# A change to a kernel

A Trainium2 kernel in Tile. Each change is traced through the code before it is run; then its result is given, and at the end why.

## The inputs

From the reference program:

~~~python
D_MODEL = 1024
BATCH = 1
SEQ = 512
DEPTH = 1
GRID_W = 64
NA_WIDTH = D_MODEL // 2
NA_HEADS = 8
NA_HEAD_DIM = NA_WIDTH // NA_HEADS
WIN_ROWS_MAX = 8
WIN_COLS = 16
POOL_WIDTH = D_MODEL - NA_WIDTH
POOL_WINDOWS = (2, 4, 8, 16)
POOL_GROUPS = len(POOL_WINDOWS)
POOL_GROUP_DIM = POOL_WIDTH // POOL_GROUPS
MIX_WIDTH = NA_WIDTH + POOL_WIDTH
IN_WIDTH = 3 * NA_WIDTH + POOL_WIDTH
D_FF = -(-8 * D_MODEL // (3 * 256)) * 256
EPS = 1e-6
HEAD_DIM = 64
N_HEADS = 8
N_KV_HEADS = 2
GROUP = N_HEADS // N_KV_HEADS
WINDOW = 128
BLOCK = 128
ATTN_SCALE = HEAD_DIM ** -0.5
ATTN_WIDTH = N_HEADS * HEAD_DIM
KV_WIDTH = N_KV_HEADS * HEAD_DIM
CONV_GROUPS = 8
CONV_WIDTH = CONV_GROUPS * 64
CONV_K = 3
IN_WIDTH_2 = ATTN_WIDTH + 2 * KV_WIDTH + 3 * CONV_WIDTH + 2 * D_MODEL
D_FF_2 = 2816
FFN_CONV_K = 3
NORM_EPS = 1e-5
_drawn_inputs = setup_inputs
def setup_inputs(seed=0):
    out = dict(first_inputs(seed))
    for name, value in second_inputs(seed + 1).items():
        if name != "x":
            out[name + "_2"] = value
    return out
def setup_inputs(seed=0):
    import zlib
    import numpy as np
    out = dict(_drawn_inputs(seed))
    spreads = {}
    factors = {'norm1_g': 3.579,
     'q_norm_g': 8.0,
     'k_norm_g': 8.0,
     'rpb': 5.164,
     'pool_scale': 4.05,
     'norm2_g': 3.542,
     'mix_norm_2': 3.828,
     'b_in_2': 3.375,
     'sinks_2': 64.0,
     'ffn_norm_2': 23.24,
     'final_norm_2': 7.721}
    for name, (base, spread) in spreads.items():
        noise = np.random.default_rng([zlib.crc32(name.encode()), seed]).standard_normal(out[name].shape)
        drawn = base * np.exp(spread * noise) if base else spread * noise
        out[name] = __import__('jax').numpy.asarray(drawn.astype(out[name].dtype))
    for name, factor in factors.items():
        out[name] = (out[name] * factor).astype(out[name].dtype)
    return out
~~~

## The kernel

This version passes the check below. Parts that the changes do not touch are left out, as marked.

~~~python
from contextlib import ExitStack
import numpy as np
import concourse.bacc as bacc
import concourse.bass as bass
import concourse.tile as tile
from concourse import mybir
F32 = mybir.dt.float32
F32R = mybir.dt.float32r
AF = mybir.ActivationFunctionType
ALU = mybir.AluOpType
P = 128
T = 512
D = 1024
KT = D // P
FF = 2816
NF = FF // P
SLOT = 528
NSLOT = 79
FAR = 1.0e30
RAW_BUFS = 4
# ... lines 21 to 27 stand in the diff
IN_FLIGHT = 4
VCOLS = {}
_off = 0
for _name, _n in (
    ("g1", KT), ("g2", KT), ("gm", KT), ("gf", KT), ("psc", 4), ("qg", 1), ("kg", 1),
# ... lines 33 to 36 left out
NVEC = _off
# ... lines 38 to 46 left out
def pack_weights(i):
    chunks = []
    def pair(wa, wb, groups):
        for ks in groups:
            blk = np.zeros((P, 4, 2, P), np.float32)
            for n, k in enumerate(ks):
                blk[:, n, 0] = wa[k * P : (k + 1) * P]
                blk[:, n, 1] = wb[k * P : (k + 1) * P]
            chunks.append(blk.reshape(P, 1024))
# ... lines 56 to 77 left out
    kg = [range(a, min(a + 4, NF)) for a in range(0, NF, 4)]
# ... lines 79 to 115 left out
N_CHUNKS = 8 + 4 + 4 + 1 + 8 + 2 * NF + 24 + 34 + 8 + 8 + 2 * NF + NF
def pack_vectors(i):
# ... lines 118 to 128 left out
    parts = {
# ... lines 130 to 159 left out
class Plan:
# ... lines 161 to 163 left out
        self.free = dict.fromkeys(self.RATE, 4.0)
        self.done = {}
# ... lines 166 to 168 left out
    def now(self):
        return self.free["tensor"]
    def ready(self, ap):
        return self.done.get(ap.tensor.name, 0.0)
    def backlog(self, name):
        return self.free[name] - self.now()
    def note(self, name, op, args, kw):
        aps = [x for x in (*args, *kw.values()) if isinstance(x, bass.AP)]
# ... lines 177 to 191 left out
        self.free[name] = start + cost
        for x in (out, kw.get("accum_out")):
            if x is not None:
                self.done[x.tensor.name] = start + cost + 0.15
class Engine:
    def __init__(self, plan, name, engine):
        self.plan, self.name, self.engine = plan, name, engine
    def __getattr__(self, op):
        fn = getattr(self.engine, op)
# ... lines 201 to 206 stand in the diff
        self.tc, self.nc = tc, Plan(tc.nc)
        self.xT, self.wpk, self.rpbp, self.gfin, self.out = xT, wpk, rpbp, gfin, out
        self.pool = ctx.enter_context(tc.tile_pool(name="s", bufs=NSLOT))
        self.wp = ctx.enter_context(tc.tile_pool(name="w", bufs=HL_BUFS))
        self.cp = ctx.enter_context(tc.tile_pool(name="c", bufs=1))
        self.pp = ctx.enter_context(tc.tile_pool(name="ps", bufs=8, space=bass.MemoryType.PSUM))
        self.dp = ctx.enter_context(tc.tile_pool(name="d", bufs=1, space=bass.MemoryType.DRAM))
        self.vec_in, self.cst_in, self.sinks_in = vec, cst, sinks
        self.n = 0
        self.raws, self.parts = {}, {}
        self.loaded = self.split = self.used = 0
    def S(self, dt=F32, shape=(P, 512)):
        self.n += 1
        return self.pool.tile(list(shape), dt, tag="s", name=f"s{self.n}")
    def small(self, shape):
        self.n += 1
        return self.cp.tile(list(shape), F32, tag=f"t{shape[1]}", bufs=16, name=f"m{self.n}")
# ... lines 224 to 226 left out
    def v(self, name, j=0):
        o, n = VCOLS[name]
        return self.vec[:, o + j : o + j + 1]
    def chunk_cols(self, i):
        if i == 16:
            return 512
        d0 = 25 + 2 * NF
        if d0 <= i < d0 + 24 and (i - d0) % 6 == 5:
            return 512
        return 1024
    def load(self, upto):
        nc = self.nc
        while self.loaded <= min(upto, N_CHUNKS - 1):
            i = self.loaded
            n = self.chunk_cols(i)
            raw = self.wp.tile([P, 1024], F32, tag="raw", bufs=RAW_BUFS, name=f"raw{i}")
            nc.sync.dma_start(out=raw[:, :n], in_=self.wpk[i][:, :n])
            self.raws[i] = raw
            self.loaded += 1
    def split_cols(self, raw, hi, lo, c):
        self.nc.scalar.copy(hi[:, c], raw[:, c])
        self.nc.vector.tensor_tensor(out=lo[:, c], in0=raw[:, c], in1=hi[:, c].bitcast(F32), op=ALU.subtract)
    def hilo(self, i):
        hi = self.wp.tile([P, 1024], F32R, tag="wh", bufs=HL_BUFS, name=f"wh{i}")
# ... lines 251 to 267 stand in the diff
            if next(g, self) is self:
                self.bg.remove(g)
    def need(self, cond):
        while not cond():
            assert self.bg
            self.nc.free["tensor"] += 0.1
            self.tick()
    def until(self, *aps, margin=MARGIN):
        while any(self.nc.ready(x) + margin > self.nc.now() for x in aps):
# ... lines 277 to 298 stand in the diff
        self.nc.scalar.activation(hi, src, AF.Copy, scale=g)
        self.nc.vector.scalar_tensor_tensor(
# ... lines 301 to 332 stand in the diff
        nc.tensor.matmul(ps, lhsT=self.ones, rhs=lo, start=False, stop=True)
        r = yield from self.rsqrt(ps, 1.0 / D, eps)
        if tables:
            nc.scalar.preload_act_table_set(tables)
# ... lines 337 to 343 stand in the diff
            c = slice(n * step + col, n * step + col + P)
            self.need(lambda: xs[k] is not None)
            self.mm3(ps, (hi[:, c], lo[:, c]), xs[k], first and n == 0, last and n == len(ks) - 1)
            self.tick()
    def pair(self, xs, groups=((0, 1, 2, 3), (4, 5, 6, 7)), pss=None, first=True, last=True):
        if pss is None:
            pss = (self.PS(), self.PS())
        for gi, ks in enumerate(groups):
            part = self.chunk()
            for m in range(2):
                self.mms(pss[m], part, m * P, xs, ks, 256, first and gi == 0, last and gi == len(groups) - 1)
        return pss
    def setup(self):
        nc = self.nc
        self.vec = self.cp.tile([P, NVEC], F32, name="vec")
# ... lines 359 to 361 left out
        self.mask2 = self.cp.tile([P, 256], F32, name="mask2")
        self.sink = self.cp.tile([P, 8], F32, name="sink")
        nc.scalar.preload_act_table_set("natural_log_exp_and_others")
        self.scaled = self.cp.tile([P, 5], F32, name="scaled")
        warm = self.S(F32R)
        nc.gpsimd.memset(warm.bitcast(F32), 0.0)
        ps = self.PS()
        for _ in range(WARM):
            nc.tensor.matmul(ps, lhsT=warm[:, :P], rhs=warm, start=True, stop=True)
        ps = warm = None
        xs = [self.S() for _ in range(KT)]
        raw = self.wp.tile([P, 1024], F32, tag="raw", bufs=RAW_BUFS, name="raw0")
        for k in range(KT):
# ... lines 375 to 377 left out
            if k < 4:
                c = slice(256 * k, 256 * k + 256)
                nc.sync.dma_start(out=raw[:, c], in_=self.wpk[0][:, c])
            if k == 3:
                self.loaded = 1
                self.load(1)
            if k == 5:
                self.load(2)
        cst = self.S()
# ... lines 387 to 410 stand in the diff
            nc.gpsimd.tensor_scalar(out=self.scaled[:, 1:], in0=self.vec[:, o : o + 4], scalar1=-0.125,
                                    scalar2=None, op0=ALU.mult)
            nc.scalar.copy(self.ones, cst[:, :128])
            nc.scalar.copy(self.blk, cst[:, 128:256])
            self.start_rstd(self.v("eps6"))
# ... lines 416 to 422 stand in the diff
        tt = self.dp.tile([16, 122 * 32], F32, name="rpbt")
        nc.sync.dma_start(
            out=tt.rearrange("i (r j) -> r i j", j=32),
            in_=bass.AP(self.rpbp.tensor, 15, [[48, 122], [-1, 16], [1, 32]]),
        )
        mask = self.S()
        nc.sync.dma_start(out=mask, in_=self.cst_in[:, 384:896])
        yield
        def src(base, n):
# ... lines 432 to 441 left out
        def mask_in(tiles):
            done = []
# ... lines 444 to 460 left out
    def by_tile(x, edge):
        if edge:
            return bass.AP(x.tensor, x.offset, [x.ap[0], [56, 2], [1, 8], [64, 8]])
        return bass.AP(x.tensor, x.offset + 8, [x.ap[0], [16, 3], [1, 16], [64, 8]])
    @staticmethod
    def in_tiles(x, edge):
        if edge:
            return x[:, :P].rearrange("p (h i r) -> p h i r", h=2, r=8)
        return x[:, P:].rearrange("p (b i r) -> p b i r", b=3, r=8)
    def qk_norm(self, ps, g, tiled, done):
# ... lines 471 to 504 stand in the diff
        self.vt[t] = yield from self.v_tok(vT)
# ... lines 506 to 545 stand in the diff
        self.a_out = [None] * 4
        for kind, t in ORDER:
            pss = self.pair(xg)
            if kind == "qk":
                got = {}
                def done(which, t=t, got=got):
                    def put(x):
                        got[which] = x
# ... lines 554 to 565 stand in the diff
                self.bg.append(self.attn1())
# ... lines 567 to 584 stand in the diff
            for j in range(2):
                xs.append(self.S())
                nc.sync.dma_start(out=xs[j], in_=self.xT[:, 2 * m + j])
# ... lines 588 to 601 stand in the diff
        yield from self.until_pe(vT)
        ps = self.PS()
        for g in range(4):
            nc.tensor.transpose(ps[:, g * P : g * P + P], in_=vT[:, g * P : g * P + P], identity=self.ident)
        vT = None
        tiles = [(self.S(F32R, (P, 2, 192)), self.S(F32R, (P, 2, 192))) for _ in range(2)]
        for x in (*tiles[0], *tiles[1]):
# ... lines 609 to 621 stand in the diff
        c = slice(64 * e, 64 * e + P)
        return hi[:, g, c], lo[:, g, c]
# ... lines 624 to 638 stand in the diff
        grp = {0: ((0, 0), (3, 0)), 1: ((0, 1), (1, 0)), 2: ((1, 1), (2, 0)), 3: ((2, 1), (3, 1))}
        def head(x, e):
# ... lines 641 to 643 left out
        def ksel(x, b):
            return bass.AP(x.tensor, x.offset + max(16 * b - 16, 0),
                           [x.ap[0], [16 if b else 48, 2], [64, 8], [1, 16]])
        def item(t, b, pt):
            q, k = self.qk[t]
            self.bias_used = t
            s = self.S()
            s3 = s.rearrange("p (e k) -> p e k", e=2)
            mx = self.small([P, 2])
            bias = self.bias[t][1 if b else 0].rearrange("p (e k) -> p e k", e=2)
            pss = (self.PS(), self.PS())
            for e in range(2):
                lh = tuple(qsel(head(x, e), b) for x in q)
# ... lines 657 to 665 stand in the diff
            yield from self.softmax(s3, 256, mx)
            sv = s.rearrange("p (e h k) -> p e h k", e=2, h=2)
# ... lines 668 to 674 left out
        def gather(t, pt):
            ps = self.PS()
            pb = ps.rearrange("p (b q) -> p b q", b=4)
            sel = {0: pb[:, 0:2], 2: pb[:, 2:4], 1: pb[:, 1:3], 3: pb[:, 0:4:3]}
            n = 0
            for g in (0, 2, 1, 3):
                for e in range(2):
                    self.mm3(sel[g], self.v_lhs(self.vt[t][g], e),
                             tuple(x[:, e] for x in pt[g]), n == 0, n == 7)
                    n += 1
# ... lines 685 to 696 stand in the diff
            return self.qk[t] is not None and len(self.bias) > t and [x[1] for x in self.qk[t]]
        yield from self.attn_pipe(item, gather, ready, lambda t: self.vt[t])
    def pt_split(self, ps, pt, where):
        nc = self.nc
        pv = ps.rearrange("p (h e q) -> p h e q", h=2, e=2)
# ... lines 702 to 714 stand in the diff
        pts, left = {}, {}
# ... lines 716 to 718 left out
        def ok(aps):
            return aps and all(self.nc.ready(x) + PE_MARGIN <= self.nc.now() for x in aps)
        while items or live or pts:
            live = [g for g in live if g in self.bg]
            if (items and len(live) < IN_FLIGHT and ok(ready(items[0][0]))
                    and max(self.nc.backlog("vector"), self.nc.backlog("scalar")) < BACKLOG):
                g = run(*items.pop(0))
                next(g)
                self.bg.append(g)
                live.append(g)
            for t in list(pts):
                if left.get(t) == 0 and ok([x[1] for x in vready(t) or ()] and
# ... lines 731 to 737 stand in the diff
        nc = self.nc
        hid = [None] * NF
        self.start_rstd(self.v("eps6"), "silu_and_others")
# ... lines 741 to 766 stand in the diff
        xg = self.xg
        self.q2, self.k2, self.vt2 = [None] * 4, None, None
        self.a_out2 = [None] * 4
        self.gates, self.nsig = [None] * 16, 0
        nc.scalar.preload_act_table_set("natural_log_exp_and_others")
# ... lines 772 to 796 stand in the diff
                self.q2[t] = x
            return put
        def put_k(x):
            self.k2 = x
# ... lines 801 to 811 stand in the diff
        ps = self.pair(xg)
        self.bg += [split_bias(ps[0], self.v("b", 4), put_k), v_post(ps[1])]
        ps = self.pair(xg)
        self.bg += [split_bias(ps[0], self.scaled[:, 3:4], put_q(2), -0.125), split_bias(ps[1], self.scaled[:, 4:5], put_q(3), -0.125)]
# ... lines 816 to 878 stand in the diff
            part = self.chunk()
            pss = (self.PS(), self.PS())
            self.mms(pss[0], part, 0, self.a_out2, range(4), P, True, True)
# ... lines 882 to 903 stand in the diff
        def head(x, e):
            return x[64 * e : 64 * e + 64]
        def item(t, n, pt):
            q = self.q2[t]
            k = self.k2
            nk = 256 if n else 128
            k0 = (n - 1) * P if n else 0
            pss = (self.PS(), self.PS())
            for e in range(2):
                lh = tuple(head(x, e)[:, n * P : n * P + P] for x in q)
                rh = tuple(head(x, e)[:, k0 : k0 + nk] for x in k)
                self.mm3(pss[e][:, :nk], lh, rh, True, True)
            q = k = lh = rh = None
            s = self.S(shape=(P, 2, nk + 1))
# ... lines 918 to 927 stand in the diff
            yield from self.softmax(s, nk, mx)
# ... lines 929 to 950 left out
        def ready(t):
            return self.q2[t] is not None and self.k2 is not None and [self.q2[t][1], self.k2[1]]
        yield from self.attn_pipe(item, gather, ready, lambda t: self.vt2)
    def ffn2(self):
        nc = self.nc
        hid = [None] * NF
        self.ht = {}
        def table():
# ... lines 959 to 982 stand in the diff
            self.bg.append(post(f, self.pair(self.xg)))
            if 2 <= f < 10:
                h, tt = divmod(f - 2, 4)
                ps = self.PS()
                for n in range(4):
                    nc.tensor.transpose(ps[:, n * P : n * P + P],
                                        in_=self.x3[4 * h + n][:, tt * P : tt * P + P], identity=self.ident)
# ... lines 990 to 995 left out
        self.xg = self.x3 = ps = None
# ... lines 997 to 1030 left out
        def unit(ps, tt, k, part, h, n=full):
# ... lines 1032 to 1037 left out
        for h in range(2):
            cols = [(full,)] * 3 + [halves if h else (full,)]
            pss = [[self.PS() for _ in cols[tt]] for tt in range(4)]
# ... lines 1041 to 1062 left out
        self.bg = []
# ... lines 1064 to 1068 left out
def kernel(**inp):
# ... lines 1070 to 1085 left out
    aps = {
# ... lines 1087 to 1097 left out
~~~

## The check

Each version is built for the chip and then run in the instruction-level simulator with its race detector on. The run must end, and the outputs must be finite and agree with the reference within bounds. A version can fail by a data race, a semaphore race, a deadlock, NaN or inf, wrong values, a read of memory that it has not written, or a refusal by the build. The simulator fills memory that was never written with NaN and refuses most reads of bytes that still belong to an earlier tile. Tile gives a tile its slot at its first write; tiles of one tag take their slots in the order in which the code first writes them, while other ready work may be reordered; a deadlock over slots is found when the kernel is built.

## Change 1, to the kernel above

~~~diff
--- before.py
+++ after.py
@@ -21,7 +21,8 @@
 HL_BUFS = 3
 AHEAD_LOAD = 5
 AHEAD_SPLIT = 2
-MARGIN = 0.2
+MARGIN = 0.1
+QUEUE = {"vector": 1.2, "scalar": 1.2, "gpsimd": 1.2}
 PE_MARGIN = 1.0
 BACKLOG = 3.0
 WARM = 8
@@ -201,6 +202,7 @@
         def call(*args, **kw):
             fn(*args, **kw)
             self.plan.note(self.name, op, args, kw)
+        call.engine = self.name
         return call
 class Net:
     def __init__(self, ctx, tc, xT, wpk, vec, rpbp, cst, gfin, sinks, out):
@@ -251,17 +253,23 @@
         lo = self.wp.tile([P, 1024], F32R, tag="wl", bufs=HL_BUFS, name=f"wl{i}")
         self.parts[i] = (hi, lo)
         return hi, lo
-    def prep(self, upto):
-        while self.split <= min(upto, N_CHUNKS - 1):
+    def prep(self):
+        while self.split < N_CHUNKS:
             i = self.split
-            self.load(i)
-            self.split_cols(self.raws.pop(i), *self.hilo(i), slice(0, self.chunk_cols(i)))
+            while i > self.used + AHEAD_SPLIT:
+                yield
+            raw, (hi, lo) = self.raws.pop(i), self.hilo(i)
+            c = slice(0, self.chunk_cols(i))
+            yield from self.do(self.nc.scalar.copy, hi[:, c], raw[:, c])
+            yield from self.do(self.nc.vector.tensor_tensor, out=lo[:, c], in0=raw[:, c],
+                               in1=hi[:, c].bitcast(F32), op=ALU.subtract)
+            raw = hi = lo = None
             self.split += 1
+            self.load(i + RAW_BUFS)
     def chunk(self):
         i = self.used
+        self.need(lambda: self.split > i)
         self.used += 1
-        self.prep(i + AHEAD_SPLIT)
-        self.load(i + AHEAD_LOAD)
         return self.parts.pop(i)
     def tick(self):
         for g in list(self.bg):
@@ -277,22 +285,23 @@
             yield
     def until_pe(self, *aps):
         return self.until(*aps, margin=PE_MARGIN)
+    def do(self, fn, *args, **kw):
+        nc, name = self.nc, fn.engine
+        named = [x for k, x in kw.items() if k not in ("out", "accum_out")]
+        aps = [x for x in (*args[0 if "out" in kw else 1 :], *named) if isinstance(x, bass.AP)]
+        while (nc.backlog(name) > QUEUE[name]
+               or any(nc.ready(x) > max(nc.free[name], nc.now()) + MARGIN for x in aps)):
+            yield
+        fn(*args, **kw)
     def mm3(self, ps, a, b, start, stop):
         nc = self.nc
         nc.tensor.matmul(ps, lhsT=a[0], rhs=b[0], start=start, stop=False)
         nc.tensor.matmul(ps, lhsT=a[0], rhs=b[1], start=False, stop=False)
         nc.tensor.matmul(ps, lhsT=a[1], rhs=b[0], start=False, stop=stop)
-    def split_of(self, src, shape=(P, 512)):
-        hi, lo = self.S(F32R, shape), self.S(F32R, shape)
-        self.nc.scalar.copy(hi, src)
-        self.nc.vector.tensor_tensor(out=lo, in0=src, in1=hi.bitcast(F32), op=ALU.subtract)
-        return hi, lo
     def split_later(self, src):
         hi, lo = self.S(F32R), self.S(F32R)
-        yield from self.until(src)
-        self.nc.scalar.copy(hi, src)
-        yield from self.until(hi)
-        self.nc.vector.tensor_tensor(out=lo, in0=src, in1=hi.bitcast(F32), op=ALU.subtract)
+        yield from self.do(self.nc.scalar.copy, hi, src)
+        yield from self.do(self.nc.vector.tensor_tensor, out=lo, in0=src, in1=hi.bitcast(F32), op=ALU.subtract)
         return hi, lo
     def split_scaled(self, src, g):
         hi, lo = self.S(F32R), self.S(F32R)
@@ -301,32 +310,39 @@
             out=lo, in0=src, scalar=g, in1=hi.bitcast(F32), op0=ALU.mult, op1=ALU.subtract
         )
         return hi, lo
+    def scaled_later(self, src, g):
+        hi, lo = self.S(F32R), self.S(F32R)
+        yield from self.do(self.nc.scalar.activation, hi, src, AF.Copy, scale=g)
+        yield from self.do(self.nc.vector.scalar_tensor_tensor, out=lo, in0=src, scalar=g,
+                           in1=hi.bitcast(F32), op0=ALU.mult, op1=ALU.subtract)
+        return hi, lo
     def rsqrt(self, src, scale, eps):
         nc = self.nc
-        yield from self.until(src)
         v, r0, a = self.S(), self.S(), self.S()
-        nc.scalar.activation(v, src, AF.Identity, scale=scale, bias=eps)
-        nc.scalar.activation(r0, v, AF.Ln)
-        nc.scalar.activation(r0, r0, AF.Exp, scale=-0.5)
-        nc.scalar.activation(a, r0, AF.Square)
-        yield from self.until(a)
-        nc.vector.scalar_tensor_tensor(out=a, in0=a, scalar=-0.5, in1=v, op0=ALU.mult, op1=ALU.mult)
+        yield from self.do(nc.scalar.activation, v, src, AF.Identity, scale=scale, bias=eps)
+        yield from self.do(nc.scalar.activation, r0, v, AF.Ln)
+        yield from self.do(nc.scalar.activation, r0, r0, AF.Exp, scale=-0.5)
+        yield from self.do(nc.scalar.activation, a, r0, AF.Square)
+        yield from self.do(nc.vector.scalar_tensor_tensor, out=a, in0=a, scalar=-0.5, in1=v, op0=ALU.mult,
+                           op1=ALU.mult)
         r = self.S()
-        nc.vector.scalar_tensor_tensor(out=r, in0=a, scalar=1.5, in1=r0, op0=ALU.add, op1=ALU.mult)
+        yield from self.do(nc.vector.scalar_tensor_tensor, out=r, in0=a, scalar=1.5, in1=r0, op0=ALU.add,
+                           op1=ALU.mult)
         return r
-    def ss_add(self, acc, x, adder=None):
-        nc = self.nc
+    def ss_add(self, x, adder, n):
         sq = self.S()
-        nc.scalar.activation(sq, x, AF.Square)
-        if acc is None:
-            return sq
-        (adder or nc.gpsimd).tensor_tensor(out=sq, in0=sq, in1=acc, op=ALU.add)
-        return sq
+        yield from self.do(self.nc.scalar.activation, sq, x, AF.Square)
+        if self.accs[n] is not None:
+            yield from self.do(adder.tensor_tensor, out=sq, in0=sq, in1=self.accs[n], op=ALU.add)
+        self.accs[n] = sq
+        self.nacc += 1
     def rstd_of(self, eps, tables=None):
         nc = self.nc
         self.rstd = None
-        acc, self.acc = self.acc, None
-        hi, lo = yield from self.split_later(acc)
+        while self.nacc < KT:
+            yield
+        hi, lo = yield from self.split_later(self.accs[0])
+        self.accs = None
         yield from self.until_pe(lo)
         ps = self.PS()
         nc.tensor.matmul(ps, lhsT=self.ones, rhs=hi, start=True, stop=False)
@@ -337,7 +353,7 @@
         self.rstd = r
     def start_rstd(self, eps, tables=None):
         self.rstd = None
-        self.bg.insert(0, self.rstd_of(eps, tables))
+        self.bg.insert(1, self.rstd_of(eps, tables))
     def mms(self, ps, part, col, xs, ks, step, first, last):
         hi, lo = part
         for n, k in enumerate(ks):
@@ -387,24 +403,23 @@
         nc.sync.dma_start(out=cst[:, :256], in_=self.cst_in[:, 128:384])
         nc.sync.dma_start(out=self.ident, in_=self.cst_in[:, :128])
         self.load(3)
-        parts = self.hilo(0)
+        parts = [self.hilo(i) for i in range(2)]
         xg = []
         for k in range(KT):
             xg.append(self.split_scaled(xs[k], self.v("g1", k)))
             if k < 4:
-                self.split_cols(raw, *parts, slice(256 * k, 256 * k + 256))
+                self.split_cols(raw, *parts[0], slice(256 * k, 256 * k + 256))
             if k == 4:
-                self.split = 1
-                self.prep(1)
+                self.split_cols(self.raws.pop(1), *parts[1], slice(0, 1024))
+                self.split = 2
+                self.load(4)
         def late():
-            accs = [None, None]
+            self.accs, self.nacc = [None, None], 0
             for k in range(KT):
-                accs[k % 2] = self.ss_add(accs[k % 2], xs[k], nc.vector if k % 2 else nc.gpsimd)
-                if k % 2:
-                    for _ in range(3):
-                        yield
-            self.acc = accs[0]
-            nc.vector.tensor_tensor(out=self.acc, in0=self.acc, in1=accs[1], op=ALU.add)
+                yield from self.ss_add(xs[k], nc.vector if k % 2 else nc.gpsimd, k % 2)
+            acc = self.accs
+            yield from self.do(nc.vector.tensor_tensor, out=acc[0], in0=acc[0], in1=acc[1], op=ALU.add)
+            acc = None
             o = VCOLS["b"][0]
             nc.gpsimd.tensor_scalar(out=self.scaled[:, :1], in0=self.v("qg"), scalar1=-0.125, scalar2=None,
                                     op0=ALU.mult)
@@ -416,7 +431,7 @@
             nc.sync.dma_start(out=self.mask2, in_=self.cst_in[:, 896:1152])
             nc.sync.dma_start(out=self.sink, in_=self.sinks_in.partition_broadcast(P))
             nc.gpsimd.tensor_scalar(out=self.sink, in0=self.sink, scalar1=-1.0, scalar2=None, op0=ALU.mult)
-        self.bg.append(late())
+        self.bg += [self.prep(), late()]
         return xg
     def bias_tiles(self):
         nc = self.nc
@@ -471,34 +486,32 @@
         nc = self.nc
         while self.rstd is None:
             yield
-        yield from self.until(ps, self.rstd)
         raw, sq = self.S(), self.S()
         if tiled:
             for e in (0, 1):
-                nc.vector.tensor_tensor(out=self.in_tiles(raw, e), in0=self.by_tile(ps, e),
-                                        in1=self.by_tile(self.rstd, e), op=ALU.mult)
+                yield from self.do(nc.vector.tensor_tensor, out=self.in_tiles(raw, e), in0=self.by_tile(ps, e),
+                                   in1=self.by_tile(self.rstd, e), op=ALU.mult)
         else:
-            nc.vector.tensor_tensor(out=raw, in0=ps, in1=self.rstd, op=ALU.mult)
+            yield from self.do(nc.vector.tensor_tensor, out=raw, in0=ps, in1=self.rstd, op=ALU.mult)
         ps = None
-        yield from self.until(raw)
-        nc.scalar.activation(sq, raw, AF.Square)
+        yield from self.do(nc.scalar.activation, sq, raw, AF.Square)
         hi, lo = self.S(F32R), self.S(F32R)
-        nc.scalar.copy(hi, sq)
-        nc.gpsimd.tensor_tensor(out=lo, in0=sq, in1=hi.bitcast(F32), op=ALU.subtract)
+        yield from self.do(nc.scalar.copy, hi, sq)
+        yield from self.do(nc.gpsimd.tensor_tensor, out=lo, in0=sq, in1=hi.bitcast(F32), op=ALU.subtract)
         yield from self.until_pe(lo)
         s = self.PS()
         nc.tensor.matmul(s, lhsT=self.blk, rhs=hi, start=True, stop=False)
         nc.tensor.matmul(s, lhsT=self.blk, rhs=lo, start=False, stop=True)
         r = yield from self.rsqrt(s, 1.0 / 64, self.v("eps6"))
-        nc.vector.scalar_tensor_tensor(out=raw, in0=raw, scalar=g, in1=r, op0=ALU.mult, op1=ALU.mult)
+        yield from self.do(nc.vector.scalar_tensor_tensor, out=raw, in0=raw, scalar=g, in1=r, op0=ALU.mult,
+                           op1=ALU.mult)
         done((yield from self.split_later(raw)))
     def v_tail(self, t, ps):
         while self.rstd is None:
             yield
-        yield from self.until(ps, self.rstd)
         vT = self.S()
-        self.nc.vector.tensor_tensor(
-            out=vT.rearrange("p (g r c) -> p g r c", g=4, r=8),
+        yield from self.do(
+            self.nc.vector.tensor_tensor, out=vT.rearrange("p (g r c) -> p g r c", g=4, r=8),
             in0=ps.rearrange("p (r g c) -> p g r c", g=4, r=8),
             in1=self.rstd.rearrange("p (r g c) -> p g r c", g=4, r=8), op=ALU.mult)
         ps = None
@@ -506,40 +519,47 @@
     def u_tail(self, g, ps):
         nc = self.nc
         w = 2 << g
-        yield from self.until(ps)
+        while self.rstd is None:
+            yield
         a = self.S(shape=(P, SLOT))
         nc.gpsimd.memset(a[:, :8], 0.0)
         nc.gpsimd.memset(a[:, 520:], 0.0)
-        nc.vector.tensor_tensor(out=a[:, 8:520], in0=ps, in1=self.rstd, op=ALU.mult)
+        yield from self.do(nc.vector.tensor_tensor, out=a[:, 8:520], in0=ps, in1=self.rstd, op=ALU.mult)
         ps = None
-        yield from self.until(a)
         cur, n, s = a, SLOT, 1
         while s < w:
             nxt = self.S(shape=(P, SLOT))
-            nc.gpsimd.tensor_tensor(out=nxt[:, : n - s], in0=cur[:, : n - s], in1=cur[:, s:n], op=ALU.add)
+            yield from self.do(nc.gpsimd.tensor_tensor, out=nxt[:, : n - s], in0=cur[:, : n - s],
+                               in1=cur[:, s:n], op=ALU.add)
             cur, n, s = nxt, n - s, 2 * s
+        nxt = None
         o = 8 - w // 2
         o0 = VCOLS["edge"][0] + EDGE_OFF[w]
         h = w // 2
-        nc.gpsimd.tensor_tensor(out=cur[:, o : o + h], in0=cur[:, o : o + h],
-                                in1=self.vec[:, o0 : o0 + h], op=ALU.mult)
+        yield from self.do(nc.gpsimd.tensor_tensor, out=cur[:, o : o + h], in0=cur[:, o : o + h],
+                           in1=self.vec[:, o0 : o0 + h], op=ALU.mult)
         if h > 1:
             e = o + T - (h - 1)
             nc.gpsimd.tensor_tensor(out=cur[:, e : e + h - 1], in0=cur[:, e : e + h - 1],
                                     in1=self.vec[:, o0 + h : o0 + 2 * h - 1], op=ALU.mult)
-        yield from self.until(cur)
         d = self.S()
-        nc.vector.scalar_tensor_tensor(out=d, in0=cur[:, o : o + T], scalar=1.0 / w,
-                                       in1=a[:, 8:520], op0=ALU.mult, op1=ALU.subtract)
+        yield from self.do(nc.vector.scalar_tensor_tensor, out=d, in0=cur[:, o : o + T], scalar=1.0 / w,
+                           in1=a[:, 8:520], op0=ALU.mult, op1=ALU.subtract)
         a = cur = None
         self.d[g] = yield from self.split_later(d)
-    def residual(self, ps, x, g, out):
-        self.nc.vector.tensor_tensor(out=x, in0=ps, in1=x, op=ALU.add)
-        out.append(self.split_scaled(x, g))
-        self.acc = self.ss_add(self.acc, x)
+    def residual(self, ps, x, g, out, n):
+        yield from self.do(self.nc.vector.tensor_tensor, out=x, in0=ps, in1=x, op=ALU.add)
+        ps = None
+        out[n] = yield from self.scaled_later(x, g)
+        yield from self.ss_add(x, self.nc.gpsimd, 0)
+    def residuals(self, pss, m, x, g, out):
+        self.bg += [self.residual(pss[j], x[2 * m + j], self.v(g, 2 * m + j), out, 2 * m + j) for j in range(2)]
+    def fresh(self):
+        self.accs, self.nacc = [None], 0
+        return [None] * KT
     def stage1(self):
         nc = self.nc
-        self.acc = self.rstd = None
+        self.rstd = None
         xg = self.setup()
         self.bias, self.bias_used = [], 0
         self.qk, self.vt, self.d = [None] * 4, [None] * 4, [None] * 4
@@ -554,12 +574,12 @@
                         if len(got) == 2:
                             self.qk[t] = (got["q"], got["k"])
                     return put
-                self.bg.insert(0, self.qk_norm(pss[1], self.v("kg"), False, done("k")))
-                self.bg.insert(1, self.qk_norm(pss[0], self.scaled[:, :1], True, done("q")))
+                self.bg.insert(1, self.qk_norm(pss[1], self.v("kg"), False, done("k")))
+                self.bg.insert(2, self.qk_norm(pss[0], self.scaled[:, :1], True, done("q")))
             elif kind == "v":
-                self.bg[0:0] = [self.v_tail(t, pss[0]), self.v_tail(t + 1, pss[1])]
+                self.bg[1:1] = [self.v_tail(t, pss[0]), self.v_tail(t + 1, pss[1])]
             else:
-                self.bg[0:0] = [self.u_tail(t + n, pss[n]) for n in range(2)]
+                self.bg[1:1] = [self.u_tail(t + n, pss[n]) for n in range(2)]
             pss = None
             if (kind, t) == ("qk", 0):
                 self.bg.append(self.bias_tiles())
@@ -567,18 +587,17 @@
         xg = None
         part = self.chunk()
         ap = [None] * 8
+        def p_part(g, ps):
+            ap[4 + g] = yield from self.scaled_later(ps, self.v("psc", g))
         for g in (2, 3, 0, 1):
             self.need(lambda: self.d[g] is not None)
             ps = self.PS()
             self.mms(ps, part, P * g, self.d, (g,), 0, True, True)
-            ap[4 + g] = self.split_scaled(ps, self.v("psc", g))
+            self.bg.insert(1, p_part(g, ps))
         ps = part = self.d = None
-        self.tick()
-        self.x2, self.xg = [None] * KT, []
-        self.acc = None
+        self.x2, self.xg = [None] * KT, self.fresh()
         def add_p(i, ps, x):
-            yield from self.until(ps)
-            nc.vector.tensor_tensor(out=x, in0=ps, in1=x, op=ALU.add)
+            yield from self.do(nc.vector.tensor_tensor, out=x, in0=ps, in1=x, op=ALU.add)
             self.x2[i] = x
         for m in range(4):
             xs = []
@@ -588,14 +607,9 @@
             ps = self.pair(ap, ((4, 5, 6, 7),))
             self.bg += [add_p(2 * m + j, ps[j], xs[j]) for j in range(2)]
             ps = None
-        for t in range(4):
-            self.need(lambda: self.a_out[t] is not None)
-            ap[t] = self.a_out[t]
         for m in range(4):
-            ps = self.pair(ap, ((0, 1, 2, 3),))
-            for j in range(2):
-                i = 2 * m + j
-                self.residual(ps[j], self.x2[i], self.v("g2", i), self.xg)
+            self.need(lambda: None not in self.x2[2 * m : 2 * m + 2])
+            self.residuals(self.pair(self.a_out, ((0, 1, 2, 3),)), m, self.x2, "g2", self.xg)
         self.a_out = None
     def v_tok(self, vT):
         nc = self.nc
@@ -609,13 +623,11 @@
             nc.gpsimd.memset(x[:, :, 64:128].bitcast(F32), 0.0)
         def sel(x):
             return bass.AP(x.tensor, x.offset, [x.ap[0], [192, 2], [128, 2], [1, 64]])
-        yield from self.until(ps)
         pv = ps.rearrange("p (a g e f) -> p a g e f", a=2, g=2, e=2)
         for a, (hi, lo) in enumerate(tiles):
-            nc.scalar.copy(sel(hi), pv[:, a])
-        yield from self.until(hi)
+            yield from self.do(nc.scalar.copy, sel(hi), pv[:, a])
         for a, (hi, lo) in enumerate(tiles):
-            nc.vector.tensor_tensor(out=sel(lo), in0=pv[:, a], in1=sel(hi).bitcast(F32), op=ALU.subtract)
+            yield from self.do(nc.vector.tensor_tensor, out=sel(lo), in0=pv[:, a], in1=sel(hi).bitcast(F32), op=ALU.subtract)
         return [(*tiles[g // 2], g % 2) for g in range(4)]
     def v_lhs(self, vt, e):
         hi, lo, g = vt
@@ -624,15 +636,13 @@
     def softmax(self, s, n, mx):
         nc = self.nc
         sm, rc = self.small([P, 2]), self.small([P, 2])
-        yield from self.until(mx)
         for e in range(2):
-            nc.scalar.activation(s[:, e], s[:, e], AF.Exp, bias=mx[:, e : e + 1], scale=-1.0,
-                                 accum_out=sm[:, e : e + 1])
-        yield from self.until(sm)
-        nc.vector.reciprocal(rc, sm)
-        nc.vector.tensor_scalar(out=s[:, 0, :n], in0=s[:, 0, :n], scalar1=rc[:, 0:1], scalar2=None,
-                                op0=ALU.mult)
-        nc.scalar.activation(s[:, 1, :n], s[:, 1, :n], AF.Copy, scale=rc[:, 1:2])
+            yield from self.do(nc.scalar.activation, s[:, e], s[:, e], AF.Exp, bias=mx[:, e : e + 1],
+                               scale=-1.0, accum_out=sm[:, e : e + 1])
+        yield from self.do(nc.vector.reciprocal, rc, sm)
+        yield from self.do(nc.vector.tensor_scalar, out=s[:, 0, :n], in0=s[:, 0, :n], scalar1=rc[:, 0:1],
+                           scalar2=None, op0=ALU.mult)
+        yield from self.do(nc.scalar.activation, s[:, 1, :n], s[:, 1, :n], AF.Copy, scale=rc[:, 1:2])
         yield from self.until_pe(s)
     def attn1(self):
         nc = self.nc
@@ -657,9 +667,8 @@
                 rh = tuple(ksel(head(x, e), b) for x in k)
                 self.mm3(pss[e][:, :256], lh, rh, True, True)
             q = k = lh = rh = None
-            yield from self.until(*pss)
             for e in range(2):
-                nc.vector.tensor_tensor_reduce(out=s3[:, e], in0=pss[e][:, :256], in1=bias[:, e], scale=1.0,
+                yield from self.do(nc.vector.tensor_tensor_reduce, out=s3[:, e], in0=pss[e][:, :256], in1=bias[:, e], scale=1.0,
                                                scalar=3.0e38, op0=ALU.add, op1=ALU.min,
                                                accum_out=mx[:, e : e + 1])
             pss = bias = None
@@ -685,12 +694,10 @@
             pt[:] = []
             self.vt[t] = None
             hi, lo = self.S(F32R), self.S(F32R)
-            yield from self.until(ps)
             for e in (0, 1):
-                nc.scalar.copy(self.by_tile(hi, e), self.in_tiles(ps, e))
-            yield from self.until(hi)
+                yield from self.do(nc.scalar.copy, self.by_tile(hi, e), self.in_tiles(ps, e))
             for e in (0, 1):
-                nc.vector.tensor_tensor(out=self.by_tile(lo, e), in0=self.in_tiles(ps, e),
+                yield from self.do(nc.vector.tensor_tensor, out=self.by_tile(lo, e), in0=self.in_tiles(ps, e),
                                         in1=self.by_tile(hi, e).bitcast(F32), op=ALU.subtract)
             self.a_out[t] = (hi, lo)
         def ready(t):
@@ -702,13 +709,11 @@
         for h, g, slot in where:
             if pt[g] is None:
                 pt[g] = (self.S(F32R, (P, 2, 2, P)), self.S(F32R, (P, 2, 2, P)))
-        yield from self.until(ps)
         for h, g, slot in where:
-            nc.scalar.copy(pt[g][0][:, :, slot], pv[:, h])
-        yield from self.until(*[pt[g][0] for _, g, _ in where])
+            yield from self.do(nc.scalar.copy, pt[g][0][:, :, slot], pv[:, h])
         for h, g, slot in where:
-            nc.vector.tensor_tensor(out=pt[g][1][:, :, slot], in0=pv[:, h],
-                                    in1=pt[g][0][:, :, slot].bitcast(F32), op=ALU.subtract)
+            yield from self.do(nc.vector.tensor_tensor, out=pt[g][1][:, :, slot], in0=pv[:, h],
+                               in1=pt[g][0][:, :, slot].bitcast(F32), op=ALU.subtract)
     def attn_pipe(self, item, gather, ready, vready):
         items = [(t, b) for t in range(4) for b in range(4)]
         live = []
@@ -731,7 +736,7 @@
                                            [x[1] for x in vready(t)] + [x[1] for x in pts[t]]):
                     g = gather(t, pts.pop(t))
                     next(g)
-                    self.bg.insert(0, g)
+                    self.bg.insert(1, g)
                     live.append(g)
             yield
     def ffn1(self):
@@ -741,26 +746,20 @@
         def post(f, pg, pu):
             while self.rstd is None:
                 yield
-            yield from self.until(pg, pu, self.rstd)
             g, u = self.S(), self.S()
-            nc.vector.tensor_tensor(out=g, in0=pg, in1=self.rstd, op=ALU.mult)
-            nc.vector.tensor_tensor(out=u, in0=pu, in1=self.rstd, op=ALU.mult)
+            yield from self.do(nc.vector.tensor_tensor, out=g, in0=pg, in1=self.rstd, op=ALU.mult)
+            yield from self.do(nc.vector.tensor_tensor, out=u, in0=pu, in1=self.rstd, op=ALU.mult)
             pg = pu = None
-            yield from self.until(g)
-            nc.scalar.activation(g, g, AF.Silu)
-            yield from self.until(g)
-            nc.vector.tensor_tensor(out=u, in0=u, in1=g, op=ALU.mult)
+            yield from self.do(nc.scalar.activation, g, g, AF.Silu)
+            yield from self.do(nc.vector.tensor_tensor, out=u, in0=u, in1=g, op=ALU.mult)
             g = None
             hid[f] = yield from self.split_later(u)
         for f in range(NF):
             self.bg.append(post(f, *self.pair(self.xg)))
-        self.xg = []
+        self.xg = self.fresh()
         kg = [tuple(range(a, min(a + 4, NF))) for a in range(0, NF, 4)]
-        self.acc = None
         for m in range(4):
-            pss = self.pair(hid, kg)
-            for j in range(2):
-                self.residual(pss[j], self.x2[2 * m + j], self.v("gm", 2 * m + j), self.xg)
+            self.residuals(self.pair(hid, kg), m, self.x2, "gm", self.xg)
         self.x3, self.x2 = self.x2, None
     def stage3(self):
         nc = self.nc
@@ -772,25 +771,22 @@
         self.start_rstd(self.v("eps5"))
         def raw_of(ps):
             r = self.S()
-            nc.vector.tensor_tensor(out=r, in0=ps, in1=self.rstd, op=ALU.mult)
+            yield from self.do(nc.vector.tensor_tensor, out=r, in0=ps, in1=self.rstd, op=ALU.mult)
             return r
         def split_bias(ps, b, put, scale=None):
             while self.rstd is None:
                 yield
-            yield from self.until(ps, self.rstd)
             if scale:
                 r = self.S()
-                nc.vector.scalar_tensor_tensor(out=r, in0=ps, scalar=scale, in1=self.rstd,
-                                               op0=ALU.mult, op1=ALU.mult)
+                yield from self.do(nc.vector.scalar_tensor_tensor, out=r, in0=ps, scalar=scale, in1=self.rstd,
+                                   op0=ALU.mult, op1=ALU.mult)
             else:
-                r = raw_of(ps)
+                r = yield from raw_of(ps)
             ps = None
             hi, lo = self.S(F32R), self.S(F32R)
-            yield from self.until(r)
-            nc.scalar.activation(hi, r, AF.Identity, bias=b)
-            yield from self.until(hi)
-            nc.vector.scalar_tensor_tensor(out=lo, in0=r, scalar=b, in1=hi.bitcast(F32),
-                                           op0=ALU.add, op1=ALU.subtract)
+            yield from self.do(nc.scalar.activation, hi, r, AF.Identity, bias=b)
+            yield from self.do(nc.vector.scalar_tensor_tensor, out=lo, in0=r, scalar=b, in1=hi.bitcast(F32),
+                               op0=ALU.add, op1=ALU.subtract)
             put((hi, lo))
         def put_q(t):
             def put(x):
@@ -801,11 +797,9 @@
         def v_post(ps):
             while self.rstd is None:
                 yield
-            yield from self.until(ps, self.rstd)
-            vT = raw_of(ps)
+            vT = yield from raw_of(ps)
             ps = None
-            yield from self.until(vT)
-            nc.scalar.activation(vT, vT, AF.Identity, bias=self.v("b", 5))
+            yield from self.do(nc.scalar.activation, vT, vT, AF.Identity, bias=self.v("b", 5))
             self.vt2 = yield from self.v_tok(vT)
         ps = self.pair(xg)
         self.bg += [split_bias(ps[0], self.scaled[:, 1:2], put_q(0), -0.125), split_bias(ps[1], self.scaled[:, 2:3], put_q(1), -0.125)]
@@ -816,63 +810,57 @@
         self.bg.append(self.attn2())
         ys, conv = [None] * 4, [None] * 4
         def c_post(c, pc, px):
-            yield from self.until(pc, px)
-            tc_, tx = raw_of(pc), raw_of(px)
+            while self.rstd is None:
+                yield
+            tc_ = yield from raw_of(pc)
+            tx = yield from raw_of(px)
             pc = px = None
-            yield from self.until(tx)
-            nc.scalar.activation(tx, tx, AF.Identity, bias=self.v("b", 14 + c))
-            yield from self.until(tx)
-            nc.vector.scalar_tensor_tensor(out=tx, in0=tc_, scalar=self.v("b", 10 + c), in1=tx,
-                                           op0=ALU.add, op1=ALU.mult)
+            yield from self.do(nc.scalar.activation, tx, tx, AF.Identity, bias=self.v("b", 14 + c))
+            yield from self.do(nc.vector.scalar_tensor_tensor, out=tx, in0=tc_, scalar=self.v("b", 10 + c),
+                               in1=tx, op0=ALU.add, op1=ALU.mult)
             ys[c] = yield from self.conv3(tx, "cw", 3 * c)
         def cb_post(c, ps):
-            yield from self.until(ps)
-            r = raw_of(ps)
+            r = yield from raw_of(ps)
             ps = None
             while ys[c] is None:
                 yield
             y = ys[c]
-            nc.vector.scalar_tensor_tensor(out=y, in0=r, scalar=self.v("b", 6 + c), in1=y,
-                                           op0=ALU.add, op1=ALU.mult)
+            yield from self.do(nc.vector.scalar_tensor_tensor, out=y, in0=r, scalar=self.v("b", 6 + c), in1=y,
+                               op0=ALU.add, op1=ALU.mult)
             conv[c] = yield from self.split_later(y)
             ys[c] = None
         def gate_post(n, ps):
-            yield from self.until(ps)
-            self.gates[n] = raw_of(ps)
+            self.gates[n] = yield from raw_of(ps)
         def sigmoids():
             while any(a is None for a in self.a_out2):
                 yield
             nc.scalar.preload_act_table_set("sigmoid_and_others")
             for n in range(16):
-                while self.gates[n] is None or self.nc.backlog("scalar") > 0.5:
+                while self.gates[n] is None:
                     yield
                 g = self.gates[n]
-                yield from self.until(g)
-                nc.scalar.activation(g, g, AF.Sigmoid, bias=self.v("b", 18 + n))
+                yield from self.do(nc.scalar.activation, g, g, AF.Sigmoid, bias=self.v("b", 18 + n))
                 self.nsig = n + 1
-                yield
         for c in range(4):
             ps = self.pair(xg)
-            self.bg.insert(0, c_post(c, *ps))
+            self.bg.insert(1, c_post(c, *ps))
         for c in range(0, 4, 2):
             ps = self.pair(xg)
-            self.bg[0:0] = [cb_post(c, ps[0]), cb_post(c + 1, ps[1])]
+            self.bg[1:1] = [cb_post(c, ps[0]), cb_post(c + 1, ps[1])]
         self.bg.append(sigmoids())
         for n in range(8):
             ps = self.pair(xg)
-            self.bg[0:0] = [gate_post(2 * n, ps[0]), gate_post(2 * n + 1, ps[1])]
+            self.bg[1:1] = [gate_post(2 * n, ps[0]), gate_post(2 * n + 1, ps[1])]
         self.xg = xg = ps = None
-        self.need(lambda: all(a is not None for a in self.a_out2 + conv + self.gates))
         merged = [None] * 8
         def merge(m, pss):
             while self.nsig < 9 + m:
                 yield
             ga, gc = self.gates[m], self.gates[8 + m]
-            yield from self.until(*pss)
-            nc.vector.tensor_tensor(out=ga, in0=pss[0], in1=ga, op=ALU.mult)
-            nc.vector.tensor_tensor(out=gc, in0=pss[1], in1=gc, op=ALU.mult)
+            yield from self.do(nc.vector.tensor_tensor, out=ga, in0=pss[0], in1=ga, op=ALU.mult)
+            yield from self.do(nc.vector.tensor_tensor, out=gc, in0=pss[1], in1=gc, op=ALU.mult)
             pss = None
-            nc.vector.tensor_tensor(out=ga, in0=ga, in1=gc, op=ALU.add)
+            yield from self.do(nc.vector.tensor_tensor, out=ga, in0=ga, in1=gc, op=ALU.add)
             merged[m] = yield from self.split_later(ga)
             self.gates[m] = self.gates[8 + m] = None
         for m in range(8):
@@ -882,22 +870,17 @@
             self.mms(pss[1], part, 512, conv, range(4), P, True, True)
             self.bg.append(merge(m, pss))
         self.a_out2 = pss = None
-        self.acc = None
-        self.xg = []
+        self.xg = self.fresh()
         for m in range(4):
-            pss = self.pair(merged)
-            for j in range(2):
-                self.residual(pss[j], self.x3[2 * m + j], self.v("gf", 2 * m + j), self.xg)
+            self.residuals(self.pair(merged), m, self.x3, "gf", self.xg)
     def conv3(self, z, name, o):
         nc = self.nc
         y = self.S()
-        yield from self.until(z)
-        nc.scalar.activation(y, z, AF.Copy, scale=self.v(name, o + 2))
-        yield from self.until(y)
-        nc.vector.scalar_tensor_tensor(out=y[:, 1:], in0=z[:, : T - 1], scalar=self.v(name, o + 1),
-                                       in1=y[:, 1:], op0=ALU.mult, op1=ALU.add)
-        nc.vector.scalar_tensor_tensor(out=y[:, 2:], in0=z[:, : T - 2], scalar=self.v(name, o),
-                                       in1=y[:, 2:], op0=ALU.mult, op1=ALU.add)
+        yield from self.do(nc.scalar.activation, y, z, AF.Copy, scale=self.v(name, o + 2))
+        yield from self.do(nc.vector.scalar_tensor_tensor, out=y[:, 1:], in0=z[:, : T - 1],
+                           scalar=self.v(name, o + 1), in1=y[:, 1:], op0=ALU.mult, op1=ALU.add)
+        yield from self.do(nc.vector.scalar_tensor_tensor, out=y[:, 2:], in0=z[:, : T - 2],
+                           scalar=self.v(name, o), in1=y[:, 2:], op0=ALU.mult, op1=ALU.add)
         return y
     def attn2(self):
         nc = self.nc
@@ -918,10 +901,9 @@
             mx = self.small([P, 2])
             sk = bass.AP(self.sink.tensor, self.sink.offset + t, [self.sink.ap[0], [4, 2], [1, 1]])
             nc.gpsimd.tensor_copy(s[:, :, nk : nk + 1], sk)
-            yield from self.until(*pss)
             for e in range(2):
-                nc.vector.tensor_tensor_reduce(
-                    out=s[:, e, :nk], in0=pss[e][:, :nk], in1=self.mask2[:, 256 - nk :], scale=1.0,
+                yield from self.do(
+                    nc.vector.tensor_tensor_reduce, out=s[:, e, :nk], in0=pss[e][:, :nk], in1=self.mask2[:, 256 - nk :], scale=1.0,
                     scalar=self.sink[:, t + 4 * e : t + 4 * e + 1], op0=ALU.add, op1=ALU.min,
                     accum_out=mx[:, e : e + 1])
             pss = None
@@ -959,24 +941,21 @@
             nc.scalar.preload_act_table_set("natural_log_exp_and_others")
             yield from self.rstd_of(self.v("eps5"), "silu_and_others")
         self.rstd = None
-        self.bg.insert(0, table())
+        self.bg.insert(1, table())
         def post(f, ps):
             while self.rstd is None:
                 yield
-            yield from self.until(*ps, self.rstd)
             zs = []
             for j in range(2):
                 z = self.S()
-                nc.vector.tensor_tensor(out=z, in0=ps[j], in1=self.rstd, op=ALU.mult)
+                yield from self.do(nc.vector.tensor_tensor, out=z, in0=ps[j], in1=self.rstd, op=ALU.mult)
                 zs.append(z)
             ps = z = None
             g = yield from self.conv3(zs[0], "fw", 3 * f)
             u = yield from self.conv3(zs[1], "fw", 3 * (NF + f))
             zs = None
-            yield from self.until(g)
-            nc.scalar.activation(g, g, AF.Silu)
-            yield from self.until(g)
-            nc.vector.tensor_tensor(out=u, in0=u, in1=g, op=ALU.mult)
+            yield from self.do(nc.scalar.activation, g, g, AF.Silu)
+            yield from self.do(nc.vector.tensor_tensor, out=u, in0=u, in1=g, op=ALU.mult)
             g = None
             hid[f] = yield from self.split_later(u)
         for f in range(NF):
~~~

### Trace

1. Hunks in the diff's order.
 - Constants: `MARGIN` goes to 0.1 and `QUEUE` appears. `call.engine = self.name` is added.
 - `prep` becomes a background generator over tags `raw` (4 buffers), `wh` and `wl` (3 buffers each). `chunk` waits on `self.split`.
 - `do` is added; `split_later`, `scaled_later` and `rsqrt` use it (tag `s`).
 - `ss_add` keeps sums in `self.accs[n]` and counts in `self.nacc`; `rstd_of` waits for `nacc` to reach KT = 8.
 - Inserts move from index 0 to 1. `setup` splits chunks 0 and 1 by hand; `late` runs the squares.
 - `qk_norm`, `v_tail`, `u_tail`, `v_tok`, `softmax`, `attn1`, `pt_split`, `ffn1`, `stage3`, `conv3`, `attn2` and `ffn2` swap `until` for `do`.
 - `residual` becomes a generator, started in pairs by `residuals`; `fresh` resets `accs` and `nacc`.
 - In `stage3` the `need` over `a_out2 + conv + gates` goes.

2. Names used by `do`. `fn.engine` is set on every `call` that `Engine.__getattr__` returns, and the `nc` in each generator is `self.nc`, the Plan, so the attribute exists. `QUEUE` holds vector, scalar and gpsimd, the only engines passed. Can the wait loop spin for ever? Every `need` round adds 0.1 to `free["tensor"]`, so backlog falls and `now()` overtakes any `ready`. It ends.

3. Weight slots. `setup` leaves `split = 2`, `used = 0`. The first tick has i = 2 and `used` = 1, and `while i > self.used + AHEAD_SPLIT` is 2 > 3, so chunk 2 is split and `self.load(6)` leaves raws 3, 4, 5, 6: four buffers. After `chunk()` returns chunk 0, `used = 1` and i = 3 is allowed, so `wh3` is emitted while chunk 0 still has matmuls to emit: four chunks over three slots. The old `prep(i + AHEAD_SPLIT)` kept three.
 Is that a cycle? `wh3` waits for chunk 0's matmuls. Those need xg, PSUM and chunk 0's parts. Downstream of `wh3` stand its `wl3`, the raw release, a later raw DMA and chunk 3's matmuls; none feeds chunk 0. The blocked copy sits on ScalarE, possibly ahead of a split that the current chunk needs, but it is taken here, unchecked, that other ready work may be reordered past it. No cycle is shown, though this costs some confidence.

4. PSUM before rstd. The tails of stage1 hold banks until `self.rstd` exists, and rstd needs its own bank. A pair is 2 x 8 x 3 = 48 matmuls, and every third one ticks. The chain in `late` is eight squares and the adds, so it should finish within the first few pairs, before eight banks fill. The cost model is left out, so this closes only as likely.

5. `late` itself. It runs `yield from self.ss_add(...)` one k at a time, so `accs[0]` and `accs[1]` are each updated by one generator. `start_rstd` follows the final add, so `rstd_of` sees the full sum. Closed by the sequential `yield from`.

6. The same `ss_add` under `residuals`. The lines:
 `self.bg += [self.residual(...) for j in range(2)]`
 `yield from self.do(self.nc.scalar.activation, sq, x, AF.Square)`
 `yield from self.do(adder.tensor_tensor, out=sq, in0=sq, in1=self.accs[n], op=ALU.add)`
 `self.accs[n] = sq`
 The argument `self.accs[n]` is evaluated when `do` is created; `do` may then yield; the store comes after. Two residual generators live at once, all with n = 0. Can the second read `accs[0]` before the first stores?

7. First pair, m = 0. Generator A finds `accs[0]` None and stores at once without a yield; B then reads A's tile and adds to it. Nothing is lost here.

8. Middle pair, m = 1, with `accs[0] = S`. Take about 0.6 per 512-column operation plus the 0.15 in `note`, and about 0.65 per tick.
 - t = 0: add A is planned 0 to 0.6, and add B 0.6 to 1.2 (vector backlog 0.6, below 1.2).
 - t = 0.65: A's Copy runs 0.75 to 1.35. B's Copy runs 1.35 to 1.95, since x of B is ready at 1.35 and `free["scalar"]` is 1.35.
 - t = 1.95: A's subtract is emitted. A's Square is emitted in the same resume, ready about 2.7. A builds the add with `in1=S` and yields, because 2.7 exceeds `max(free["gpsimd"], now()) + 0.1` when GpSimd is idle.
 - Same tick, B resumes: its subtract passes (2.1 against vector free 2.1), its Square passes (scalar backlog 0.6), and B also builds its add with `in1=S`.
 - Later A stores S + a, then B stores S + b. The term a is gone.

9. Does this depend on those exact times? With the 0.1 ticks of `need`, A's Square queues behind B's Copy, and B's subtract and Square follow at once while backlog is still about 1.15. The window from A's Square to its add is a whole Square, and B trails A by about one operation, so overlap is the normal case. The costs in `note` are left out, but a Square with non-zero cost forces A's yield.

10. Does a later line catch it? `self.nacc += 1` runs for both, so `while self.nacc < KT` ends at 8 with up to three of eight terms missing. `rstd_of` uses only `self.accs[0]`. The tiles read are written and still referenced, so no NaN, race or unwritten read arises: each instruction is ordered, on the wrong operand.

11. Size of the effect. Each term is the sum of squares of 128 of the 1024 channels. Losing three of eight makes rstd about sqrt(8/5) = 1.26 times too large; losing one gives about 1.07. That factor multiplies every gate and up projection in `ffn1`, and the same loss recurs before `stage3` and `ffn2`. Nothing later cancels it.

12. Remaining places. `merge` without the removed `need` is covered by `self.need(lambda: xs[k] is not None)` in `mms` and by `while self.nsig < 9 + m`. `a_out2 = None` comes after eight rounds of ticks, so `sigmoids` has passed its test. `cb_post` and `gate_post` do not test `self.rstd`, but they follow seven pairs, in whose ticks the short chain of `rstd_of` likely ends. `p_part` takes `g` and `ps` as arguments, so nothing binds late. For Silu against the table switch, every `hid` entry is non-None before `stage3` loads its set.

13. Weighing. The four-over-three weight slots in step 3 could refuse at build only if reordering could not pass the blocked copy; no cycle was found. The lost update in steps 6 to 10 follows from the plan's own timing and corrupts three norms with finite numbers. The forecast is a build that runs to the end and disagrees with the reference.

Verdict before the run: it gives wrong values (chance of passing: 8 in 100).

### Result

The version deadlocked.

~~~text
DeadlockException: Deadlock detected!
Tile wh11_651 (needed by I-653, InstTensorCopy from kernel.py::203) is waiting for a slot of tag 'wh' of pool 'w' (bufs=3); all of that tag's slots are held by wh10_611, wh8_465, wh9_527.
Tile raw15_655 (needed by I-656, InstDMACopy from kernel.py::245) is waiting for a slot of tag 'raw' of pool 'w' (bufs=4); all of that tag's slots are held by raw11_414, raw12_487, raw13_563, raw14_615.
If the tiles on a line above must be live at the same time, raise bufs= for their tag or give some of them another tag.
  line 1070, in kernel: with tile.TileContext(nc) as tc, ExitStack() as ctx:
~~~

## Trying a fix

Step 3 counted this case and closed it wrongly. Tag `wh` has 3 slots, held by `wh8`, `wh9` and `wh10`; `chunk` raises `used` to 9 on handing out chunk 8, and `while i > self.used + AHEAD_SPLIT` then admits i = 11. So I-653 can write `wh11` only after matmuls of chunk 8 that the code emits later. The `raw15` line follows from it: its slot needs `raw11`, which the blocked split still reads, while `raw12` to `raw14` wait their turn. Likely a matmul of chunk 8 stands behind background work that needs ScalarE past I-653. The repair must keep at most chunks `used` - 1, `used` and `used` + 1, as the old `prep(i + AHEAD_SPLIT)` did. The test in `prep` is the only gate for both `wh` and `wl`; more buffers would cost SBUF space.

~~~diff
--- before.py
+++ after.py
@@ -257,5 +257,5 @@
         while self.split < N_CHUNKS:
             i = self.split
-            while i > self.used + AHEAD_SPLIT:
+            while i >= self.used + AHEAD_SPLIT:
                 yield
             raw, (hi, lo) = self.raws.pop(i), self.hilo(i)
~~~

With `>=`, chunk i is split only once `used` is at least i - 1, when all matmuls of chunk i - 3 are already emitted, so `wh` and `wl` wait only on earlier code. `chunk` cannot starve: at `used` = i the test admits i and i + 1. The raw count stays four. PSUM before `rstd` stays likely, not proven. The lost update of steps 6 to 10 is untouched and may now show as wrong values, which weighs most. Chance of passing: 22 in 100.

The patched version gave wrong values.

~~~text
output 0 (1, 512, 1024): relative error 3.798e-01 (under 2e-2 is asked for); farthest at (0, 41, 242): 10.770196914672852 for -4.324331760406494
~~~

### A second try, on top of the first

The first fault is gone: the version builds and runs to the end, so the slot count of the first try was right. What shows is a second fault that it hid, a relative error of 3.798e-01 against 2e-2, with finite values. Steps 6 to 10 name it. `residuals` starts two generators with n = 0; each passes `in1=self.accs[n]` to `do`, may yield there, and only then runs `self.accs[n] = sq`. Both can read the same old sum, and the later store drops the earlier term, while `self.nacc` still reaches 8, so `rstd_of` takes a sum that is too small. Change 1 set this off by making `residual` yield. One repair is to make reading the sum and taking it one step without a yield. `late` runs its terms one after another and is sound. `ss_add` is the one place that all three later norms share.

~~~diff
--- before.py
+++ after.py
@@ -333,6 +333,8 @@
         sq = self.S()
         yield from self.do(self.nc.scalar.activation, sq, x, AF.Square)
-        if self.accs[n] is not None:
-            yield from self.do(adder.tensor_tensor, out=sq, in0=sq, in1=self.accs[n], op=ALU.add)
+        while self.accs[n] is not None:
+            acc, self.accs[n] = self.accs[n], None
+            yield from self.do(adder.tensor_tensor, out=sq, in0=sq, in1=acc, op=ALU.add)
+            acc = None
         self.accs[n] = sq
         self.nacc += 1
~~~

A generator now empties `accs[n]` before it can yield. A second one then finds None and stores its own sum, which the first takes in its next round, so each partial sum has one owner. When `nacc` is 8 all terms are in `accs[0]`. `late` still ends with two full sums. The number of additions stays seven per norm, and only their order can change. One more `s` tile may be live, against 79. The risk left is another fault behind this one. Chance of passing: 84 in 100.

The patched version passed the check.

The run confirms that the build ends and the values agree; the patched version was not run on a chip. Both edits cure their faults, the second over the first; the accumulator edit was not tested alone. The first gives up one chunk of early splitting and keeps the background generator. The second try calls `ss_add` "the one place that all three later norms share"; `residual` and `rstd_of` are shared too. That chunk i - 3's matmuls are all emitted rests partly on left-out `ffn2` lines.

## Why change 1 failed

Before the change `prep` ran inside `chunk`, so no tick between the current chunk's matmuls could split a further one. The message names the tiles that hold the slots, but not the work that keeps the matmuls of chunk 8 back, so that link stays inferred.

The second fault has a rule of its own. A background generator can lose control at every `yield`, so a shared sum that is read before one and stored after it can be updated by another generator in between. The arguments of `do` are evaluated when it is created, ahead of its waits. Before the change `residual` ran without a yield, and nothing could come between its read and its store.

On a chip. The build stops while the instructions are being ordered, so no program exists and nothing reaches a chip.

The trace in hindsight. Step 3 counted correctly, "four chunks over three slots", then let it go with "other ready work may be reordered past it. No cycle is shown". Reordering was taken as an escape, but under `with tc.manual_schedule():` each engine keeps the written order, and in it the slot's release lay behind the waiting write. Step 13 then let the build fault stand below the accumulator fault.

Steps 6 to 10 found a real second fault, which the first one hid: with the build cured the values were wrong, and the patched version, which takes the old sum out of `self.accs[n]` before it can yield, passed. The timings in step 8 are assumed, since the costs in `note` are left out. Step 9's "forces A's yield" is too strong: `do` compares the Square's ready time with `max(nc.free[name], nc.now()) + MARGIN`, so a GpSimd queue planned past that time but within `QUEUE` lets A emit its add at once. The verdict named wrong values, but the unpatched version never got as far as computing any.

To carry over. When a prefetch moves from the point where a chunk is taken to a background generator that ticks between that chunk's matmuls, count the chunk still in use against the tag's `bufs`. Where `tc.manual_schedule()` fixes the order on the engines, an excess whose release is emitted after the waiting write should be treated as a likely deadlock. When a function becomes a generator, look also for shared state that it reads before a `yield` and stores after it.
